# A change to a kernel

A Trainium2 kernel in raw Bass. Each change is traced through the code before it is run; then its result is given, and at the end why.

## The inputs

From the reference program:

~~~python
D_MODEL = 1024
BATCH = 1
SEQ = 512
DEPTH = 2
HEAD_DIM = 64
N_ATTN_HEADS = 8
ATTN_WIDTH = N_ATTN_HEADS * HEAD_DIM
DILATED_PATTERNS = ((128, 1), (512, 4), (2048, 16))
ROPE_THETA = 10000.0
NEG_INF = -1e30
N_DELTA_HEADS = 4
DELTA_DK = 128
DELTA_DV = 128
DELTA_K_WIDTH = N_DELTA_HEADS * DELTA_DK
DELTA_V_WIDTH = N_DELTA_HEADS * DELTA_DV
DELTA_CONV = 4
DELTA_CHUNK = 64
MIX_WIDTH = ATTN_WIDTH + DELTA_V_WIDTH
IN_COLS = 3 * ATTN_WIDTH + 2 * DELTA_K_WIDTH + 2 * DELTA_V_WIDTH + 2 * N_DELTA_HEADS
D_FF = 2816
FFN_CONV = 3
EPS = 1e-6
CHUNK = 64
POOL_WIDTH = D_MODEL // 2
POOL_WINDOWS = (2, 4, 8, 16)
N_POOL_GROUPS = len(POOL_WINDOWS)
POOL_GROUP = POOL_WIDTH // N_POOL_GROUPS
ATTN_WIDTH_2 = D_MODEL - POOL_WIDTH
N_HEADS = ATTN_WIDTH_2 // HEAD_DIM
ROPE_DIM = HEAD_DIM // 4
ROPE_THETA_2 = 500000.0
IDX_HEADS = 8
IDX_DIM = 64
IDX_ROPE_DIM = IDX_DIM // 4
TOPK_MAX = 256
Q_BLOCK = 64
D_FF_2 = 4 * D_MODEL
IN_WIDTH = sum(SPLITS)
def setup_inputs(seed=0):
    out = dict(first_inputs(seed))
    for name, value in second_inputs(seed + 1).items():
        if name != "x":
            out[name + "_2"] = value
    return out
def setup_inputs(seed=0):
    import zlib
    import numpy as np
    out = dict(_drawn_inputs(seed))
    spreads = {}
    factors = {'ffn_conv_b': 3.306,
     'g_pre_mix_2': 3.429,
     'pool_scale_2': 4.934,
     'g_post_mix_2': 4.716,
     'g_pre_ffn_2': 4.478,
     'g_post_ffn_2': 5.022}
    for name, (base, spread) in spreads.items():
        noise = np.random.default_rng([zlib.crc32(name.encode()), seed]).standard_normal(out[name].shape)
        drawn = base * np.exp(spread * noise) if base else spread * noise
        out[name] = __import__('jax').numpy.asarray(drawn.astype(out[name].dtype))
    for name, factor in factors.items():
        out[name] = (out[name] * factor).astype(out[name].dtype)
    return out
~~~

## The kernel

This version passes the check below. Parts that the changes do not touch are left out, as marked.

~~~python
from contextlib import ExitStack
import math
import numpy as np
import concourse.bass as bass
from concourse import mybir
F32 = mybir.dt.float32
F32R = mybir.dt.float32r
I32 = mybir.dt.int32
ALU = mybir.AluOpType
ACT = mybir.ActivationFunctionType
AX_X = mybir.AxisListType.X
P = 128
S = 512
D = 1024
KD = D // P
NT = S // P
# ... lines 17 to 21 left out
HD = 64
HN = 4
CH = 64
# ... lines 25 to 31 left out
HCH = 16
# ... lines 33 to 38 left out
GROUPS = (28 + 16 + 2 * NJ + KD, 21 + 16 + NH2 + KD * FCHUNKS)
# ... lines 40 to 50 left out
SQ_OUT = ((16, 32), (8, 24))
# ... lines 52 to 56 left out
HALVES_IN = 18
def mixer_order():
# ... lines 59 to 76 left out
        out += [("scaled", 1, 0)] * (k == 15) + [("tile", 1, 0)] * (k == 16) + [("gated", 1, 0)] * (k == 18)
    done = 0
# ... lines 79 to 85 left out
    for m, step in enumerate(scans[1]):
# ... lines 87 to 89 left out
        done = upto
    out += fill(HALVES_IN + 6) + [("scaled", 3, 0)]
    done = HALVES_IN + 6
# ... lines 93 to 152 left out
    at, o = {}, 0
    for n, w in table:
        at[n] = (o, w)
# ... lines 156 to 160 left out
def constants():
# ... lines 162 to 166 left out
    inv = (1.0 / (np.float32(10000.0) ** (np.arange(0, HD, 2, dtype=np.float32) / np.float32(HD)))).astype(np.float32)
# ... lines 168 to 171 left out
    count = ((dist >= 0) & (dist <= 128)).astype(np.float64) + ((dist >= 0) & (dist % 4 == 0)) + ((dist >= 0) & (dist % 16 == 0))
    put("count", np.where(count > 0, np.log(np.maximum(count, 1)), NEG))
    for name, half, rot in (("turn1", 32, 64), ("turn2", 8, 16)):
# ... lines 175 to 206 left out
        self.sem = ctx.enter_context(nc.semaphore(name))
        self.per, self.credit = per, credit
    def at(self, w, k):
        return self.credit + (LAYERS * self.per[0] if w.b else 0) + w.L * self.per[w.b] + k
# ... lines 211 to 213 left out
def build(nc, d):
    ctx = ExitStack()
    with ctx:
        def sb(name, shape, dt, c=ctx):
            return c.enter_context(nc.sbuf_tensor(name, shape, dt))
        def signal(name, first, second, credit=0):
            return Signal(ctx, nc, name, (first, second), credit)
        par = sb("par", [P, PAR_W], F32)
        root = sb("root", [P, 2, 4 * NT], F32)
# ... lines 223 to 226 left out
        hH = sb("hH", [P, KD, S], F32R)
# ... lines 228 to 231 left out
        sq = sb("sq", [P, 2, S], F32)
# ... lines 233 to 268 left out
        with ExitStack() as share:
            mT2 = sb("mT2", [P, KD, S], F32, share)
# ... lines 271 to 278 left out
        with ExitStack() as share:
# ... lines 280 to 282 left out
            v2 = sb("v2", [P, NT, S], F32, share)
# ... lines 284 to 291 left out
            iw = sb("iw", [P, NT, 8], F32, share)
# ... lines 293 to 306 left out
        bank = [ctx.enter_context(nc.psum_tensor(f"bank{i}", [P, S], F32)) for i in range(8)]
        ACC = bank[0:2]
        STAT = bank[2]
        DB = bank[0:3]
# ... lines 311 to 316 stand in the diff
            pair = y // 2
            return ((PT, OA), (STAT, TRO))[pair % 2 if pair < 14 else 0][y % 2]
        SIDE = (bank[5], bank[6])
        def cst(name, a=0, b=None):
            o, n = CAT[name]
            return const[:, o + a:o + (n if b is None else b)]
        def prm(w, name, a, b):
            o = (PA2 if w.b else PA1)[name][0]
            return par[:, o + a:o + b]
# ... lines 326 to 331 left out
        acc_free = [signal(f"acc_free{b}", GROUPS[0] // 2, (GROUPS[1] + 1 - b) // 2, 1) for b in range(2)]
        piece_ready = signal("piece_ready", *PIECES)
        piece_hi = signal("piece_hi", *PIECES)
        piece_lo = signal("piece_lo", *PIECES, 2)
# ... lines 336 to 350 stand in the diff
        acc_scaled = signal("acc_scaled", 12 + 2 * NJ, 0)
        par_loaded = signal("par_loaded", 16, 16)
        par_in = signal("par_in", 1, 1)
        gates_in = signal("gates_in", 1, 1)
# ... lines 355 to 403 left out
        const_rest = ctx.enter_context(nc.semaphore("const_rest"))
        x_in = [ctx.enter_context(nc.semaphore(f"x_in{q}")) for q in range(4)]
        pos_in = ctx.enter_context(nc.semaphore("pos_in"))
        rope_sin_in = ctx.enter_context(nc.semaphore("rope_sin_in"))
# ... lines 408 to 413 stand in the diff
            return ap[:, 0:HN * CH].rearrange("p (h c) -> p h c", c=CH)
        def state_of(c):
            return sq[:, c % 3 - 1, :].rearrange("p (h c) -> p h c", c=P) if c % 3 else state[:, :, :]
        def out_stat(t, i):
# ... lines 418 to 434 left out
        MN, SUM, RS = 0, 4, 8
        PTS = ((pt1[:, 0, :], pt1[:, 1, :], *(r[:, :, :].rearrange("p h c -> p (h c)") for r in xtb)),
               (pt2[:, 0, :], pt2[:, 1, :], turn2[:, 0, :], turn2[:, 1, :]))
        def bias_of(b, i):
            if b == 0:
                return cst("count", S - P * (i + 1), S)
# ... lines 441 to 472 left out
        def pre_weight(w, half, k):
            return prm(w, "preff", k, k + 1) if half else par_next[:, k:k + 1]
# ... lines 475 to 493 left out
        def half_bank(b, h, second):
            return (ACC if b else SC)[half_at(b, h, second)[0]]
# ... lines 496 to 514 left out
        MT = (mT1, mT2)
        SQ_SUM = (rstd, sq_sum2)
        block = ctx.enter_context(nc.Block())
        @block.sync
        def _(sp):
            sp.dma_start(const[:, 0:CONST_FIRST], d["const"][:, 0:CONST_FIRST]).then_inc(const_in, 16)
            def load(w, src, i2, s):
# ... lines 522 to 524 left out
                sp.dma_start(dst, src).then_inc(loaded[s].sem, 16)
# ... lines 526 to 530 left out
            def halves(w, name, first_unit, p):
                second, j = divmod(p - HALF_OF[w.b][0], 4)
                src = d[name][bass.ds(first_unit + 2 * j, 2), :, 512 * second:512 * second + 512]
# ... lines 534 to 556 left out
            sp.wait_ge(x_ready.sem, x_ready.at(Where(1, LAYERS), 0))
# ... lines 558 to 563 left out
        def _(pool):
# ... lines 565 to 592 left out
            def piece_low(w, n, src, dst, hi, shape=lambda ap: ap):
                pool.wait_ge(piece_hi.sem, piece_hi.at(w, n + 1))
                pool.tensor_tensor(dst, shape(src), hi.bitcast(F32), ALU.subtract).then_inc(piece_lo.sem, 1)
# ... lines 596 to 606 left out
            def level(w, t, l):
                pool.tensor_tensor(eb[t % 2][:, :, 0:CH], ab[t % 2][:, :, 0:CH],
                                   over_heads(cst("level", l * CH, l * CH + CH)), ALU.mult).then_inc(lt_ready.sem, 1)
# ... lines 610 to 613 left out
            for q in range(4):
                pool.wait_ge(x_in[q], 16)
                pool.nop().then_inc(x_ready.sem, 2)
# ... lines 617 to 669 left out
            for L in range(LAYERS):
# ... lines 671 to 676 left out
                for u in range(IN2):
# ... lines 678 to 680 left out
                    if j is not None and j < N_ROT[1]:
                        bk, a = acc_of(w, u)
                        pool.wait_ge(acc_free[bk].sem, acc_free[bk].at(w, a + 1))
# ... lines 684 to 718 left out
        def _(act):
            for ring in (w_hi, unit_done, *acc_free, sq_used, sc_read, turn_done, ix_used):
                act.nop().then_inc(ring.sem, ring.credit)
            def w_high(w, i2, s):
                act.wait_ge(loaded[s].sem, loaded[s].at(w, 16 * (i2 + 1)))
                act.wait_ge(unit_done.sem, unit_done.at(w, 2 * i2 + s - 1))
                act.activation(wH[:, s, :], raw[:, s, :], ACT.Copy).then_inc(w_hi.sem, 1)
            def high_of(w, p):
                if w.b and p == WPOOL:
                    act.wait_ge(loaded[p % 2].sem, loaded[p % 2].at(w, 16 * (p // 2 + 1)))
                    act.activation(pwH[:, :], raw[:, p % 2, 0:S], ACT.Copy).then_inc(w_hi.sem, 1)
# ... lines 730 to 733 left out
            def second_high(w, half):
                p = FIRST[w.b][half] + 1
                act.wait_ge(loaded[1].sem, loaded[1].at(w, 16 * (p // 2 + 1)))
                act.activation(second_of(w, half)[0], raw[:, 1, :], ACT.Copy).then_inc(w_hi.sem, 1)
            def third_high(w, half):
# ... lines 739 to 741 left out
                act.activation(wH[:, 1, :], raw[:, 0, :], ACT.Copy).then_inc(w_hi.sem, 1)
            def fourth_high(w, half):
                p = FIRST[w.b][half] + 3
                act.wait_ge(loaded[1].sem, loaded[1].at(w, 16 * (p // 2 + 1)))
                act.activation(fourth_of(w, half)[0], raw[:, 1, :], ACT.Copy).then_inc(w_hi.sem, 1)
# ... lines 747 to 749 left out
                act.wait_ge(unit_done.sem, unit_done.at(w, 2 * i2 + s + 1))
            def piece_high(w, n, src, dst, shape=lambda ap: ap):
                act.wait_ge(piece_ready.sem, piece_ready.at(w, n + 1))
                act.activation(dst, shape(src), ACT.Copy).then_inc(piece_hi.sem, 1)
# ... lines 754 to 762 stand in the diff
                first = w.b == 0 and type(w.L) is int and w.L == 0 and half == 0
                if not first:
                    third_high(w, half)
# ... lines 766 to 773 stand in the diff
                    third_high(w, half)
                fourth_high(w, half)
                act.wait_ge(sq_used.sem, sq_used.at(w, r0 + KD))
                act.activation(sq[:, 0, :], STAT[:, :], ACT.Copy).then_inc(parts_copied.sem, 1)
                act.wait_ge(norm_summed.sem, norm_summed.at(w, half + 1))
                act.activation(root[:, 0, 0:NT], STAT[:, 0:NT], ACT.Sqrt, bias=cst("eps"),
                               scale=1.0 / (32 * D)).then_inc(norm_root.sem, 1)
                if half == 0:
                    act.activation(par[:, :], par_next[:, :], ACT.Copy).then_inc(par_in.sem, 1)
# ... lines 783 to 786 left out
                act.activation(rstd[:, :], STAT[:, :], ACT.Copy).then_inc(rstd_ready.sem, 1)
            def turn_input(w, j, i2, s, bank_i, scale):
                unit_wait(w, i2, s)
                act.wait_ge(turn_done.sem, turn_done.at(w, j - 1))
                src = THIRD if 2 * i2 + s == 2 else ACC[bank_i]
                act.activation(turn_src(w.b, j), src[:, :], ACT.Copy,
                               scale=scale).then_inc(acc_free[bank_i].sem, 1)
            def attention(w, n):
                q, k, v, sc, _, ao, st, _, n0 = ATT[w.b]
                pt = PTS[w.b]
                if n < 32:
                    act.wait_ge(nmin.sem, nmin.at(w, n + 1))
                    wd = P * (att_step(n)[1] + 1)
                    act.activation(sc[:, n % 2, 0:wd], sc[:, n % 2, 0:wd], ACT.Exp,
                                   bias=st[:, MN + n % 4:MN + n % 4 + 1], scale=-1.0,
                                   accum_out=st[:, SUM + n % 4:SUM + n % 4 + 1]).then_inc(prob.sem, 1)
                m = n - 1
                if 0 <= m < 32:
# ... lines 805 to 808 left out
                    act.activation(pt[m % 4][:, 0:wd], PT[:, 0:wd], ACT.Copy).then_inc(pt_copied.sem, 1)
                if n % 8 == 2 and n >= 10:
# ... lines 811 to 814 left out
                    act.activation(ao, OA[:, :], ACT.Copy).then_inc(sum_copied.sem, 1)
                if w.b and n % 8 == 2 and n >= 10:
                    f = (n - 10) // 8
                    piece_high(w, N_ATT2 + f, piece[:, f % 2, :], att_place(w, f, hH), heads)
            def first_half(w, h):
                p, (bk, a) = HALF_OF[w.b][0] + h // 2, half_at(w.b, h, 0)
# ... lines 821 to 824 left out
                act.activation(MT[w.b][:, h, :], half_bank(w.b, h, 0)[:, :], ACT.Copy).then_inc(acc_free[bk].sem, 1)
                if h % 2:
                    high_of(w, p + 2)
            def second_halves(w):
                for h in range(KD):
# ... lines 830 to 842 stand in the diff
                act.wait_ge(gate_a.sem, gate_a.at(w, 1))
                act.activation(gcol(E1, E1 + 16), gcol(AX, AX + 16), ACT.Exp, scale=-1.0)
                act.activation(gv[:, EBV:EBV + 16].rearrange("p (t h) -> p t h", h=4),
                               gv[:, BA:BA + 32].rearrange("p (t c) -> p t c", c=8)[:, :, 0:4], ACT.Exp, scale=-1.0)
                act.activation(gcol(EA, EA + 4), prm(w, "alog", 0, 4), ACT.Exp)
                act.drain()
                act.activation(gcol(SP_, SP_ + 16), gcol(E1, E1 + 16), ACT.Ln, bias=cst("one"))
# ... lines 850 to 852 left out
            def rope_angles():
                act.wait_ge(rope_sin_in, 1)
                act.activation(rope2[:, 1, :], angles(2), ACT.Sin)
                act.activation(rope2[:, 0, :], angles(3), ACT.Sin, bias=cst("halfpi"), scale=-1.0)
# ... lines 857 to 860 left out
            for L in range(LAYERS):
                w = Where(0, L)
                norm(w, 0)
                for u in range(24):
                    slots = ATT_AT.get(u + 1, ())
                    if u < 12:
# ... lines 867 to 876 left out
                        continue
# ... lines 878 to 881 left out
                    act.activation(xconv(c), ACC[u % 2][:, :], ACT.Copy,
                                   scale=prm(w, "dconv", 4 * c + 3, 4 * c + 4)).then_inc(conv_in.sem, 1)
# ... lines 884 to 886 left out
                    act.wait_ge(acc_free[u % 2].sem, acc_free[u % 2].at(w, u // 2 + 1))
                    act.activation(tanh_of(c), xconv(c), ACT.Tanh, scale=0.5).then_inc(tanh_done.sem, 1)
# ... lines 889 to 893 left out
                for kind, a, k in ORDER:
# ... lines 895 to 898 left out
                    elif kind == "l2":
# ... lines 900 to 904 left out
                        act.activation(l2_stat(a), l2_stat(a), ACT.Exp, bias=cst(("qscale", "kscale")[a]),
                                       scale=-0.5).then_inc(l2_rstd.sem, 1)
                    elif kind == "piece":
# ... lines 908 to 911 left out
                        act.wait_ge(acc_free[a % 2].sem, acc_free[a % 2].at(w, 13 + a // 2))
# ... lines 913 to 923 left out
                    elif kind == "pre":
                        for t in (2 * a, 2 * a + 1):
                            e = ev_pre(t, k)
                            free = d_free[e % 3]
# ... lines 928 to 933 left out
                            elif k == 4:
                                act.activation(xb[t % 2][:, :, 0:CH], by_chunk(DB[e % 3]), ACT.Copy).then_inc(free.sem, 1)
                            elif k in (5, 8, 11, 14, 17):
                                act.activation(mb[t % 2][:, :, 0:CH], by_chunk(DB[e % 3]), ACT.Copy).then_inc(free.sem, 1)
                            elif k == 21:
                                act.activation(dv[:, :, t * P:t * P + P], heads(DB[e % 3][:, :]), ACT.Copy).then_inc(free.sem, 1)
                            elif k == 22:
                                for p0, src in ((0, DB[e % 3]), (CH, SIDE[t % 2])):
                                    last = act.activation(dk[:, :, t * P + p0:t * P + p0 + CH], by_chunk(src), ACT.Copy)
                                last.then_inc(free.sem, 1)
                    elif kind == "out":
# ... lines 945 to 951 left out
                        act.activation(out_stat(a, 1), out_stat(a, 1), ACT.Exp, scale=-0.5).then_inc(out_rstd.sem, 1)
# ... lines 953 to 958 left out
                def hidden_pair(i, q, banks=ACC, units=((0, 0), (1, 0)), late=False):
                    i2 = i * 2 + q + 18
                    for s in range(2):
# ... lines 962 to 965 left out
                        act.activation(mT1[:, 2 * q + s, :], banks[s][:, :], ACT.Identity,
                                       bias=prmd(w, "fbias", i * 4 + 2 * q + s),
                                       scale=prmd(w, "fconv", i * 12 + 6 * q + 3 * s + 2)).then_inc(glu_in.sem, 1)
# ... lines 969 to 971 left out
                        if s == 0:
                            act.wait_ge(acc_free[0].sem, acc_free[0].at(w, i2 + 5))
# ... lines 974 to 993 left out
            for L in range(LAYERS):
                w = Where(1, L)
                norm(w, 0)
                for u in range(IN2):
                    for y in (2 * pair + h for pair in IX_AT.get(u, ()) for h in range(2)):
# ... lines 999 to 1001 left out
                        act.activation(ir[:, y % 4, 0:wd], index_bank(y)[:, 0:wd], ACT.Relu,
                                       scale=HD ** -0.5).then_inc(ix_relu.sem, 1)
# ... lines 1004 to 1024 left out
                def hidden(c, i, s):
                    bk, n = (33 + s) % 2, N_HID2 + HCH * c + s
                    act.wait_ge(acc_free[bk].sem, acc_free[bk].at(w, i + 12 * c + 18 + s + 1))
                    act.wait_ge(piece_lo.sem, piece_lo.at(w, i * 2 + n - 1))
                    act.activation(piece[:, s, :], relu[:, s, :], ACT.Square).then_inc(piece_ready.sem, 1)
                    act.activation(hidH2[:, bass.ds(i * 2 + s, 1), :], relu[:, s, :],
                                   ACT.Square).then_inc(piece_hi.sem, 1)
                hidden(0, 0, 0)
                hidden(0, 0, 1)
                for c in range(FCHUNKS):
# ... lines 1035 to 1038 left out
                    for k in range(KD):
                        bk = (49 + k) % 2
                        next_high(w, k + 23 + 16 * c, 0)
                        if c == FCHUNKS - 1 and k == KD - 1:
                            second_high(next_layer(w), 0)
                        unit_wait(w, k + 23 + 16 * c, 1)
# ... lines 1045 to 1052 stand in the diff
        @block.vector
        def _(dve):
            def new_piece(w, n):
                dve.wait_ge(piece_lo.sem, piece_lo.at(w, n - 1))
            def low(w, half, k):
                dve.wait_ge(h_high.sem, h_high.at(w, KD * half + k + 1))
                dve.scalar_tensor_tensor(hL[:, k, :], x[:, k, :], pre_weight(w, half, k), hH[:, k, :].bitcast(F32),
# ... lines 1060 to 1073 stand in the diff
                if after:
                    lows(*after)
            def lows(w, half):
                for k in range(KD):
                    low(w, half, k)
                dve.wait_ge(norm_root.sem, norm_root.at(w, half + 1))
                dve.reciprocal(rtok[:, :], root[:, 0, 0:NT]).then_inc(norm_inv.sem, 1)
# ... lines 1081 to 1084 left out
            def sum_output(w, half, of_bank=None):
                r0 = SQ_OUT[w.b][half]
                for k in range(KD):
                    if of_bank:
                        of_bank(k)
                    if 1 <= k < KD - 1:
                        dve.wait_ge(sq_ready.sem, sq_ready.at(w, r0 + k + 1))
# ... lines 1092 to 1108 stand in the diff
                                         ALU.mult).then_inc(dn_act.sem, 1)
            def normalise(w, i, h):
                tile = (dq, dk)[i][:, h, :]
                dve.wait_ge(l2_rstd.sem, l2_rstd.at(w, 2 - i))
# ... lines 1113 to 1117 left out
            def norm_scales(w):
                dve.wait_ge(rstd_ready.sem, rstd_ready.at(w, 1))
                dve.wait_ge(par_in.sem, par_in.at(w, 1))
                source = (rope2[:, 0, :], rope2[:, 1, :]) if w.b else (cst("cos1"), cst("sin1"))
                for to, table in zip(rope_r(w.b), source):
# ... lines 1123 to 1126 left out
            def unit_scaled(w, u, out, sem, banks=ACC):
                dve.wait_ge(unit_done.sem, unit_done.at(w, u + 1))
                dve.tensor_tensor(out, banks[u % 2][:, :], rstd[:, :], ALU.mult).then_inc(sem, 1)
            def turn_finish(w, j):
# ... lines 1131 to 1133 left out
                if j < N_ROT[w.b]:
# ... lines 1135 to 1141 left out
                    dve.tensor_tensor(turn_dst(w.b, j), t1, t2, ALU.add).then_inc(turn_done.sem, 1)
                    dve.drain()
                else:
                    f = j - N_ROT[w.b]
                    dve.tensor_tensor(ATT[w.b][2][:, :, f * P:f * P + P], heads(SC[j % 2][:, :]),
                                      rtok[:, :].unsqueeze(2).broadcast_to([P, NT, P]),
                                      ALU.mult).then_inc(turn_done.sem, 1)
            def attention(w, n):
# ... lines 1150 to 1163 left out
                if 0 <= m < 32:
# ... lines 1165 to 1167 left out
                    dve.reciprocal(st[:, r:r + 1], st[:, SUM + c:SUM + c + 1]).then_inc(rsum.sem, 1)
# ... lines 1169 to 1177 left out
            def convolve(w, c):
                u = c + 12
                dve.wait_ge(conv_in.sem, conv_in.at(w, c + 1))
                for lag in (1, 2, 3):
                    last = dve.scalar_tensor_tensor(xconv(c)[:, lag:S], ACC[u % 2][:, 0:S - lag],
# ... lines 1183 to 1186 left out
                last.then_inc(acc_free[u % 2].sem, 1)
# ... lines 1188 to 1225 left out
            def delta_pre(w, t, k):
                e = ev_pre(t, k)
                full, psum, free = heads(DB[e % 3][:, :]), by_chunk(DB[e % 3]), d_free[e % 3].sem
# ... lines 1229 to 1235 left out
                if k == 0:
                    dve.wait_ge(gr_exp.sem, gr_exp.at(w, t + 1))
                    for p0 in (0, CH):
                        ch = slice(p0, p0 + CH)
                        last = dve.tensor_tensor(eb[t % 2][ch, :, 0:CH], DB[e % 3][ch, :].rearrange(
                            "p (h c) -> p h c", c=P)[:, :, ch],
                            cst("causal")[ch, :].unsqueeze(1).broadcast_to([CH, HN, CH]), ALU.add)
                    last.then_inc(free, 1)
                    dve.drain()
                    dve.tensor_tensor(E, E, per_head(tile4(SM, t), CH), ALU.subtract).then_inc(e_in.sem, 1)
                elif k == 1:
                    dve.wait_ge(e_ready.sem, e_ready.at(w, t + 1))
                    dve.tensor_tensor(A, psum, E, ALU.mult).then_inc(free, 1)
                elif k == 2:
                    dve.tensor_tensor(A, psum, A, ALU.mult).then_inc(free, 1)
                elif k == 3:
                    dve.tensor_tensor(qkT[:, t, :, 0:CH], psum, E, ALU.mult).then_inc(free, 1)
# ... lines 1253 to 1257 left out
                    dve.tensor_tensor(XT, over_heads(cst("unit")), E, ALU.subtract).then_inc(xt_ready.sem, 1)
                elif k in (6, 9, 12, 15):
                    dve.tensor_tensor(X, X, psum, ALU.subtract).then_inc(free, 1)
                elif k in (7, 10, 13, 16, 18):
                    dve.tensor_tensor(XT, XT, psum, ALU.subtract).then_inc(free, 1)
                elif k == 19:
                    dve.tensor_tensor(kdec[:, t, :, :], full, per_head(tile4(KD_, t)), ALU.mult)
                    dve.tensor_tensor(wide_a, full, per_head(tile4(BG, t)), ALU.mult)
                    dve.drain().then_inc(free, 1)
                elif k == 20:
                    dve.tensor_tensor(wide, full, per_head(tile4(HB, t)), ALU.mult).then_inc(free, 1)
# ... lines 1269 to 1322 left out
            for L in range(LAYERS):
# ... lines 1324 to 1326 left out
                for u in range(24):
# ... lines 1328 to 1332 left out
                    if u >= 12:
                        unit_scaled(w, u, ACC[u % 2][:, :], acc_scaled.sem)
# ... lines 1335 to 1354 left out
                for kind, a, k in ORDER:
                    if kind == "att":
                        attention(w, a)
                    elif kind == "zout":
                        unit_scaled(w, 24 + a, zT[:, a, :], acc_free[a % 2].sem, SC)
# ... lines 1360 to 1379 left out
                def hidden_pair(i, q, banks=ACC):
                    for s in range(2):
# ... lines 1382 to 1386 left out
                        for lag in (1, 2):
                            last = dve.scalar_tensor_tensor(
# ... lines 1389 to 1393 left out
                        last.then_inc(acc_free[s].sem, 1)
# ... lines 1395 to 1406 left out
            def index_score(w, y):
# ... lines 1408 to 1412 left out
                else:
                    dve.scalar_tensor_tensor(score, r, iw[:, i, h:h + 1], score, ALU.mult,
                                             ALU.add).then_inc(ix_used.sem, 1)
# ... lines 1416 to 1448 left out
            def pool_window(w, g):
                win = 2 << g
                u = pu[:, g % 2, :]
                unit_scaled(w, POOL_U + g, u, acc_free[(POOL_U + g) % 2].sem)
                dve.drain()
                src = u
                for step in range(g + 1):
# ... lines 1456 to 1459 left out
                    src = dst
                other = sc2[:, (g + 1) % 2, 0:win]
                dve.tensor_tensor(other, src[:, 0:win], cst("icnt", 0, win), ALU.mult)
                new_piece(w, N_PD2 + g)
                dve.scalar_tensor_tensor(piece[:, g % 2, :], src, 1.0 / win, u, ALU.mult, ALU.subtract)
# ... lines 1465 to 1467 left out
            for L in range(LAYERS):
# ... lines 1469 to 1495 left out
                def hidden(c, i, s, third=False):
                    bk = (33 + s) % 2
                    src = THIRD if third else ACC[bk]
                    dve.wait_ge(unit_done.sem, unit_done.at(w, i * 2 + 30 + 32 * c + s + 1))
                    dve.wait_ge(piece_hi.sem, piece_hi.at(w, i * 2 + N_HID2 + HCH * c + s - 1))
                    dve.scalar_tensor_tensor(relu[:, s, :], src[:, :], 0.0, rstd[:, :], ALU.max,
                                             ALU.mult).then_inc(acc_free[bk].sem, 1)
# ... lines 1503 to 1505 left out
                for c in range(FCHUNKS):
                    with dve.Fori(2 - 2 * c, HCH // 2) as i:
                        for s in range(2):
                            hidden(c, i, s)
# ... lines 1510 to 1516 stand in the diff
        def _(pe):
            pe.wait_ge(warm_in, 1)
            for _ in range(36):
                pe.matmul(WARM[:, 0:P], eb[0][:, 0, :], eb[0][:, 0, :], start=True, stop=True)
            pe.wait_ge(const_in, 16)
            ident = cst("ident")
            def unit(w, i2, s, bk, a2, tiles, rhs_hi, rhs_lo, first=True, last=True, pieces=None, w0=0, done=True,
                     out=None, between=(), whole=(0, 0), after={}, own=None):
                pe.wait_ge(w_lo.sem, w_lo.at(w, 2 * i2 + s + 1))
                if first and out is None:
                    pe.wait_ge(acc_free[bk].sem, acc_free[bk].at(w, a2))
                for k in range(tiles):
# ... lines 1529 to 1533 left out
                    for j, (wt, rhs) in enumerate(((hi, rhs_hi(k)), (lo, rhs_hi(k)), (hi, rhs_lo(k)))):
                        mm = pe.matmul((out or ACC[bk])[:, :], wt[:, c:c + P], rhs, start=first and k == 0 and j == 0,
                                       stop=last and k == tiles - 1 and j == 2)
                    for n, small in enumerate(between):
# ... lines 1538 to 1541 left out
                if done is None:
                    return mm
                mm.then_inc(unit_done.sem, 1)
            def h_hi(k):
                return hH[:, k, :]
            def h_lo(k):
                return hL[:, k, :]
            def token_sums(out, squares, **group):
# ... lines 1550 to 1562 stand in the diff
            def first_three(w, i2, banks, a2, half):
                for s in range(2):
                    pe.wait_ge(w_lo.sem, w_lo.at(w, 2 * i2 + s + 1))
                    pe.wait_ge(acc_free[banks[s]].sem, acc_free[banks[s]].at(w, a2[s]))
                three = (wH[:, 0, :], wL[:, 0, :]), second_of(w, half), (wH[:, 1, :], wL[:, 1, :])
                out = ACC[banks[0]], ACC[banks[1]], THIRD
                late = w.b == 0 and w.L == 0 and half == 0
                def high_step(k, u):
                    for j, wt in enumerate(three[u]):
                        pe.matmul(out[u][:, :], wt[:, k * P:k * P + P], hH[:, k, :], start=k == 0 and j == 0, stop=False)
# ... lines 1573 to 1600 left out
            def norm_parts(w, half):
                r0 = SQ_NORM[w.b][half]
                for k in range(KD):
                    pe.wait_ge(sq_ready.sem, sq_ready.at(w, r0 + k + 1))
                    q = 32 * (k % 4)
                    mm = pe.matmul(STAT[q:q + 32, :], cst("ones", 0, 32), MT[w.b][:, k, :], start=k < 4, stop=k >= 4)
                mm.then_inc(sq_used.sem, KD)
            def norm_sums(w, half):
                pe.wait_ge(parts_copied.sem, parts_copied.at(w, half + 1))
                add_token_sums(STAT, sq[:, 0, :], True, True).then_inc(norm_summed.sem, 1)
            def norm_scale(w, half):
                pe.wait_ge(norm_inv.sem, norm_inv.at(w, half + 1))
                spread_tokens(STAT, rtok).then_inc(norm_spread.sem, 1)
# ... lines 1614 to 1625 stand in the diff
                else:
                    pe.wait_ge(l2_copied.sem, l2_copied.at(w, c))
                pe.wait_ge(sq_ready.sem, sq_ready.at(w, 8 + c + 1))
                pe.matmul(STAT[:, :], cst("ones"), sq[:, c % 2, :], start=True, stop=True).then_inc(sq_used.sem, 1)
# ... lines 1630 to 1639 left out
            def turn(w, j):
                src = turn_src(w.b, j)
                bk, a = acc_of(w, unit_of_turn(w.b, j))
                pe.wait_ge(acc_free[bk].sem, acc_free[bk].at(w, a + 1))
                if j < N_ROT[w.b]:
                    pe.matmul(SC[j % 2][:, :], cst("turn2" if w.b else "turn1"), src, start=True,
                              stop=True).then_inc(turned.sem, 1)
                else:
                    for t in range(NT):
                        tr = pe.transpose(SC[j % 2][:, t * P:t * P + P], src[:, t * P:t * P + P], ident)
# ... lines 1650 to 1656 left out
            def narrow_turn(w):
                for t in range(NT):
                    tr = pe.matmul(OA[:, t * 8:t * 8 + 8], gates_place(w.b)[:, t * P:t * P + P], cst("fold"),
                                   start=True, stop=True)
                tr.then_inc(gates_done.sem, 1)
            def keep_warm(free, n):
                for _ in range(n):
                    pe.matmul(free[:, 0:P], cst("ones"), ident, start=True, stop=True)
# ... lines 1665 to 1676 left out
            def half_step(w, h, k, second):
                p, (bk, a) = HALF_OF[w.b][second] + h // 2, half_at(w.b, h, second)
                out = half_bank(w.b, h, second)
                if k == 0:
                    if h % 2 == 0:
                        pe.wait_ge(w_lo.sem, w_lo.at(w, p + 1))
                    pe.wait_ge(acc_free[bk].sem, acc_free[bk].at(w, a))
# ... lines 1684 to 1686 left out
                elif h == 0 and k == 0:
                    pe.wait_ge(piece_lo.sem, piece_lo.at(w, N_DN1 + NT if second else N_ATT1 + 4))
# ... lines 1689 to 1699 left out
            def gate_step(w, h, k):
                u = 24 + h
                if k == 0:
                    pe.wait_ge(w_lo.sem, w_lo.at(w, u + 1))
                    pe.wait_ge(sc_read.sem, sc_read.at(w, 32))
                    pe.wait_ge(acc_free[h % 2].sem, acc_free[h % 2].at(w, u // 2))
# ... lines 1706 to 1764 left out
            def delta_small(w):
                pe.wait_ge(g_ready.sem, g_ready.at(w, 1))
                for b in range(2):
                    pe.wait_ge(acc_free[b].sem, acc_free[b].at(w, 12))
# ... lines 1769 to 1777 left out
            def delta_pre(w, t, k):
# ... lines 1779 to 1799 left out
                for h in range(HN):
# ... lines 1801 to 1808 left out
                    for p0 in (0, CH):
                        ch, cols = slice(p0, p0 + CH), slice(t * P + p0, t * P + p0 + CH)
# ... lines 1811 to 1876 left out
            for L in range(LAYERS):
# ... lines 1878 to 1924 left out
                with pe.Fori(0, KD // 2) as i:
                    for m in range(2):
                        for u in range(3):
                            y = 3 * m + u
                            unit(w, i * 3 + 40 + y // 2, y % 2, m, i + 44, min(8, NJ - 8 * u),
                                 lambda k, u=u: hidH1[:, 8 * u + k, :], lambda k, u=u: hidL1[:, 8 * u + k, :],
                                 first=u == 0, last=u == 2, pieces=N_HID1 + 8 * u if m == 0 else None)
                output_sum(w, 1)
            with pe.Fori(0, LAYERS) as L:
# ... lines 1934 to 1964 left out
                for c in range(FCHUNKS):
# ... lines 1966 to 1968 left out
                    with pe.Fori(0, KD // 2) as i:
                        for m in range(2):
                            for s in range(2):
                                unit(w, i * 2 + 23 + 16 * c + m, s, (49 + m) % 2, i + 12 * c + 26 + m, KD,
                                     lambda k, s=s: hidH2[:, 8 * s + k, :], lambda k, s=s: hidL2[:, 8 * s + k, :],
                                     first=s == 0, last=s == 1,
# ... lines 1975 to 2037 left out
~~~

## The check

Each version is built for the chip and then run in the instruction-level simulator with its race detector on. The run must end, and the outputs must be finite and agree with the reference within bounds. A version can fail by a data race, a semaphore race, a deadlock, NaN or inf, wrong values, a read of memory that it has not written, or a refusal by the build. The simulator fills memory that was never written with NaN and refuses most reads of bytes that still belong to an earlier tile. The race detector takes semaphore waits and drains, with what follows from them, as order. Queue order serves between TensorE's matmuls and transposes, except in the row-tile case below; on another engine it does not order a compute instruction's write after an earlier compute instruction's read, whatever the distance. It also counts as data races, when nothing orders them, two engines on one PSUM bank and 32-partition quadrant, reads included; two matmuls from different row tiles of one tiling mode into one bank and quadrant; and two Pool instructions in which different Q7 cores both read or both write the same 16 partitions, the cores being counted from each operand's start partition. A wait on an engine's compute instruction covers its earlier compute instructions. Most reads of SBUF or PSUM bytes last written under another tensor's name are refused, padding included.

## Change 1, to the kernel above

~~~diff
--- before.py
+++ after.py
@@ -311,6 +311,8 @@
         SC = bank[3:5]
         PT, OA, TRO = bank[5:8]
         OSUM, R1, WARM = bank[5], bank[6], bank[4]
+        OSUMS = OSUM, bank[3]
+        R_FIRST, R_ALL = (bank[6], bank[4]), bank[3]
         THIRD, FOURTH = bank[5], bank[7]
         MIX = (bank[2], bank[7])
         def index_bank(y):
@@ -336,15 +338,19 @@
         sq_ready = signal("sq_ready", 40, 32)
         sq_used = signal("sq_used", 40, 32, 2)
         sq_summed = signal("sq_summed", 2, 2)
+        last_add = signal("last_add", 1, 2)
+        last_sq = signal("last_sq", 2, 2)
+        sums_half = signal("sums_half", 2, 2)
         parts_copied = signal("parts_copied", 2, 2)
         norm_summed = signal("norm_summed", 2, 2)
         norm_root = signal("norm_root", 2, 2)
         norm_inv = signal("norm_inv", 2, 2)
         norm_spread = signal("norm_spread", 2, 2)
         rstd_ready = signal("rstd_ready", 2, 2)
-        out_root = signal("out_root", 2, 2)
-        out_inv = signal("out_inv", 2, 2)
-        out_spread = signal("out_spread", 2, 2)
+        out_root = signal("out_root", 4, 4)
+        out_inv = signal("out_inv", 4, 4)
+        out_spread = signal("out_spread", 6, 6)
+        x_half = signal("x_half", 2, 2)
         x_ready = signal("x_ready", 2 * KD, 2 * KD, KD)
         h_high = signal("h_high", 2 * KD, 2 * KD)
         h_low = signal("h_low", 2 * KD, 2 * KD)
@@ -408,6 +414,7 @@
         rope_ready = ctx.enter_context(nc.semaphore("rope_ready"))
         stored = ctx.enter_context(nc.semaphore("stored"))
         warm_in = ctx.enter_context(nc.semaphore("warm_in"))
+        TOKENS = (slice(0, S // 2), slice(S // 2, S))
         def heads(ap):
             return ap.rearrange("p (h c) -> p h c", c=P)
         def by_chunk(ap):
@@ -754,9 +761,22 @@
             def square(w, r, s, src, scale=1.0):
                 act.wait_ge(sq_used.sem, sq_used.at(w, r - 1))
                 act.activation(sq[:, s, :], src, ACT.Square, scale=scale).then_inc(sq_ready.sem, 1)
+            def last_squares(w, half, src, ready, count):
+                r = SQ_OUT[w.b][half] + KD - 1
+                a, b = TOKENS
+                act.wait_ge(sq_used.sem, sq_used.at(w, r - 1))
+                if ready:
+                    act.wait_ge(last_add.sem, last_add.at(w, half + 1))
+                act.activation(sq[:, 1, a], src[:, a], ACT.Square).then_inc(last_sq.sem, 1)
+                if ready:
+                    act.wait_ge(ready.sem, count)
+                act.activation(sq[:, 1, b], src[:, b], ACT.Square).then_inc(sq_ready.sem, 1)
             def output_root(w, half):
+                act.wait_ge(sums_half.sem, sums_half.at(w, half + 1))
+                act.activation(root[:, 0, 0:NT // 2], OSUM[:, 0:NT // 2], ACT.Sqrt, bias=cst("eps"),
+                               scale=1.0 / D).then_inc(out_root.sem, 1)
                 act.wait_ge(sq_used.sem, sq_used.at(w, SQ_OUT[w.b][half] + KD))
-                act.activation(root[:, 0, 0:NT], OSUM[:, 0:NT], ACT.Sqrt, bias=cst("eps"),
+                act.activation(root[:, 0, NT // 2:NT], OSUMS[1][:, NT // 2:NT], ACT.Sqrt, bias=cst("eps"),
                                scale=1.0 / D).then_inc(out_root.sem, 1)
             def norm(w, half):
                 r0 = SQ_NORM[w.b][half]
@@ -766,8 +786,12 @@
                 if half == 0:
                     act.wait_ge(par_loaded.sem, par_loaded.at(w, 16))
                 for k in range(KD):
+                    cols = TOKENS[1] if k == 0 and not first else slice(0, S)
+                    if k == 0 and not first:
+                        act.wait_ge(x_half.sem, x_half.at(w, half))
+                        act.activation(hH[:, 0, TOKENS[0]], x[:, 0, TOKENS[0]], ACT.Copy, scale=pre_weight(w, half, 0))
                     act.wait_ge(x_ready.sem, x_ready.at(w, KD * (half - 1) + k + 1))
-                    act.activation(hH[:, k, :], x[:, k, :], ACT.Copy,
+                    act.activation(hH[:, k, cols], x[:, k, cols], ACT.Copy,
                                    scale=pre_weight(w, half, k)).then_inc(h_high.sem, 1)
                     act.activation(MT[w.b][:, k, :], x[:, k, :], ACT.Square).then_inc(sq_ready.sem, 1)
                 if first:
@@ -830,13 +854,19 @@
                     bk, a = half_at(w.b, h, 1)
                     if h == KD - 1:
                         second_high(w, 1)
+                    if h == KD - 1:
+                        last_squares(w, 0, MT[w.b][:, h, :], acc_free[bk], acc_free[bk].at(w, a + 1))
+                        continue
                     act.wait_ge(acc_free[bk].sem, acc_free[bk].at(w, a + 1))
                     square(w, SQ_OUT[w.b][0] + h, h % 2, MT[w.b][:, h, :])
                     if h % 2 and h < KD - 1:
                         high_of(w, HALF_OF[w.b][1] + h // 2 + 2)
             def out_unit(w, k, s, j2, half, bank_i):
                 unit_wait(w, j2, s)
-                square(w, SQ_OUT[w.b][half] + k, k % 2, ACC[bank_i][:, :])
+                if k == KD - 1:
+                    last_squares(w, half, ACC[bank_i][:, :], None, 0)
+                else:
+                    square(w, SQ_OUT[w.b][half] + k, k % 2, ACC[bank_i][:, :])
                 act.activation(MT[w.b][:, k, :], ACC[bank_i][:, :], ACT.Copy)
                 act.drain().then_inc(acc_free[bank_i].sem, 1)
             def gate_functions(w):
@@ -1045,8 +1075,12 @@
                         if c == 0:
                             act.activation(mT2[:, k, :], ACC[bk][:, :], ACT.Copy).then_inc(acc_free[bk].sem, 1)
                         else:
-                            act.wait_ge(acc_free[bk].sem, acc_free[bk].at(w, k // 2 + 12 * c + 26 + k % 2 + 1))
-                            square(w, SQ_OUT[1][1] + k, k % 2, mT2[:, k, :])
+                            freed = acc_free[bk].at(w, k // 2 + 12 * c + 26 + k % 2 + 1)
+                            if k == KD - 1:
+                                last_squares(w, 1, mT2[:, k, :], acc_free[bk], freed)
+                            else:
+                                act.wait_ge(acc_free[bk].sem, freed)
+                                square(w, SQ_OUT[1][1] + k, k % 2, mT2[:, k, :])
                         if c == 0 or k < KD - 1:
                             next_high(w, k + 23 + 16 * c, 1)
                 output_root(w, 1)
@@ -1060,14 +1094,23 @@
                                          ALU.mult, ALU.subtract).then_inc(h_low.sem, 1)
             def residual(w, half, name, after):
                 m = MT[w.b]
-                dve.wait_ge(out_root.sem, out_root.at(w, half + 1))
-                dve.reciprocal(root[:, 1, 0:NT], root[:, 0, 0:NT]).then_inc(out_inv.sem, 1)
-                dve.wait_ge(out_spread.sem, out_spread.at(w, half + 1))
+                for part in range(2):
+                    tok = slice(NT // 2 * part, NT // 2 * part + NT // 2)
+                    dve.wait_ge(out_root.sem, out_root.at(w, 2 * half + part + 1))
+                    dve.reciprocal(root[:, 1, tok], root[:, 0, tok]).then_inc(out_inv.sem, 1)
                 if after and after[1] == 0:
                     dve.wait_ge(par_loaded.sem, par_loaded.at(after[0], 16))
-                for k in range(KD):
-                    scaled = OSUM[:, :] if k == 0 else m[:, k, :]
-                    dve.scalar_tensor_tensor(scaled, m[:, k, :], prm(w, name, k, k + 1), R1[:, :],
+                for part, cols in enumerate(TOKENS):
+                    dve.wait_ge(out_spread.sem, out_spread.at(w, 3 * half + part + 1))
+                    dve.scalar_tensor_tensor(OSUM[:, cols], m[:, 0, cols], prm(w, name, 0, 1),
+                                             R_FIRST[part][:, cols], ALU.mult, ALU.mult)
+                dve.drain()
+                for cols, done in zip(TOKENS, (x_half, x_ready)):
+                    dve.tensor_tensor(x[:, 0, cols], x[:, 0, cols], OSUM[:, cols], ALU.add).then_inc(done.sem, 1)
+                dve.wait_ge(out_spread.sem, out_spread.at(w, 3 * half + 3))
+                for k in range(1, KD):
+                    scaled = m[:, k, :]
+                    dve.scalar_tensor_tensor(scaled, m[:, k, :], prm(w, name, k, k + 1), R_ALL[:, :],
                                              ALU.mult, ALU.mult)
                     dve.drain()
                     dve.tensor_tensor(x[:, k, :], x[:, k, :], scaled, ALU.add).then_inc(x_ready.sem, 1)
@@ -1092,17 +1135,24 @@
                         first = sq[:, 0, :] if k == 1 else SQ_SUM[w.b][:, :]
                         dve.tensor_tensor(SQ_SUM[w.b][:, :], first, sq[:, k % 2, :],
                                           ALU.add).then_inc(sq_used.sem, 2 if k == 1 else 1)
-                        dve.drain()
-                dve.drain().then_inc(sq_summed.sem, 1)
+                        if k < KD - 2:
+                            dve.drain()
+                        else:
+                            dve.drain().then_inc(sq_summed.sem, 1)
+            def add_out(w, half, k, bank_, free):
+                m = MT[w.b]
+                if k < KD - 1:
+                    dve.tensor_tensor(m[:, k, :], m[:, k, :], bank_[:, :], ALU.add).then_inc(free.sem, 1)
+                else:
+                    for cols, done in zip(TOKENS, (last_add, free)):
+                        dve.tensor_tensor(m[:, k, cols], m[:, k, cols], bank_[:, cols], ALU.add).then_inc(done.sem, 1)
             def add_half(w, h):
                 p, (bk, a) = HALF_OF[w.b][1] + h // 2, half_at(w.b, h, 1)
-                m = MT[w.b]
                 if h % 2:
                     dve.wait_ge(unit_done.sem, unit_done.at(w, p + 1))
                 else:
                     dve.wait_ge(half_done.sem, half_done.at(w, 4 + h // 2 + 1))
-                dve.tensor_tensor(m[:, h, :], m[:, h, :], half_bank(w.b, h, 1)[:, :],
-                                  ALU.add).then_inc(acc_free[bk].sem, 1)
+                add_out(w, 0, h, half_bank(w.b, h, 1), acc_free[bk])
             def silu(w, c):
                 dve.wait_ge(tanh_done.sem, tanh_done.at(w, c + 1))
                 dve.scalar_tensor_tensor((dq, dk, dv)[c // 4][:, c % 4, :], tanh_of(c), 1.0, xconv(c), ALU.add,
@@ -1510,7 +1560,7 @@
                 def add_chunk(k):
                     bk = (49 + k) % 2
                     dve.wait_ge(unit_done.sem, unit_done.at(w, 46 + 32 * (FCHUNKS - 1) + 2 * k + 2))
-                    dve.tensor_tensor(mT2[:, k, :], mT2[:, k, :], ACC[bk][:, :], ALU.add).then_inc(acc_free[bk].sem, 1)
+                    add_out(w, 1, k, ACC[bk], acc_free[bk])
                 sum_output(w, 1, add_chunk)
                 residual(w, 1, "postff", layer_after(w))
         @block.tensor
@@ -1550,13 +1600,13 @@
                 for t in range(NT):
                     mm = pe.matmul(out(t), squares[:, t * P:t * P + P], cst("ones", 0, 1), **group)
                 return mm
-            def add_token_sums(bank_, squares, first, last):
-                for t in range(NT):
+            def add_token_sums(bank_, squares, first, last, tiles_=range(NT)):
+                for t in tiles_:
                     mm = pe.matmul(bank_[:, t:t + 1], squares[:, t * P:t * P + P], cst("ones", 0, 1),
-                                   start=first and t == 0, stop=last and t == NT - 1)
+                                   start=first and t == tiles_[0], stop=last and t == tiles_[-1])
                 return mm
-            def spread_tokens(bank_, inv):
-                for t in range(NT):
+            def spread_tokens(bank_, inv, tiles_=range(NT)):
+                for t in tiles_:
                     mm = pe.matmul(bank_[:, t * P:t * P + P], inv[:, t:t + 1].broadcast_to([P, P]), ident,
                                    start=True, stop=True)
                 return mm
@@ -1614,12 +1664,18 @@
             def output_sum(w, half):
                 r0 = SQ_OUT[w.b][half]
                 pe.wait_ge(sq_summed.sem, sq_summed.at(w, half + 1))
-                add_token_sums(OSUM, SQ_SUM[w.b], True, False)
+                tiles_ = range(NT // 2), range(NT // 2, NT)
+                for part in range(2):
+                    add_token_sums(OSUMS[part], SQ_SUM[w.b], True, False, tiles_[part])
+                pe.wait_ge(last_sq.sem, last_sq.at(w, half + 1))
+                add_token_sums(OSUM, sq[:, 1, :], False, True, tiles_[0]).then_inc(sums_half.sem, 1)
                 pe.wait_ge(sq_ready.sem, sq_ready.at(w, r0 + KD))
-                add_token_sums(OSUM, sq[:, (KD - 1) % 2, :], False, True).then_inc(sq_used.sem, 1)
-                pe.wait_ge(out_inv.sem, out_inv.at(w, half + 1))
-                spread_tokens(R1, root[:, 1, :]).then_inc(out_spread.sem, 1)
-                keep_warm(WARM, 10)
+                add_token_sums(OSUMS[1], sq[:, 1, :], False, True, tiles_[1]).then_inc(sq_used.sem, 1)
+                for part in range(2):
+                    pe.wait_ge(out_inv.sem, out_inv.at(w, 2 * half + part + 1))
+                    spread_tokens(R_FIRST[part], root[:, 1, :], tiles_[part]).then_inc(out_spread.sem, 1)
+                spread_tokens(R_ALL, root[:, 1, :]).then_inc(out_spread.sem, 1)
+                keep_warm(STAT, 3)
             def l2_sum(w, c):
                 if c == 0:
                     pe.wait_ge(rstd_ready.sem, rstd_ready.at(w, 1))
~~~

### Trace

1. The hunks, in order.
- Names: `OSUMS` = banks 5 and 3, `R_FIRST` = banks 6 and 4, `R_ALL` = bank 3.
- Signals: `last_add` (1,2); `last_sq`, `sums_half`, `x_half` (2,2); `out_root` and `out_inv` go to 4 per layer, `out_spread` to 6.
- `TOKENS`: columns 0:256 and 256:512.
- ScalarE: `last_squares` writes `sq[:, 1, :]` in halves; `output_root` writes `root[:, 0, 0:2]`, then `2:4`.
- ScalarE `norm`: `hH[:, 0, :]` in halves, the first after `x_half`.
- ScalarE `second_halves`, `out_unit` and the chunk loop call `last_squares` for tile 7.
- VectorE `residual`: two reciprocals, tile 0 in halves, tiles 1 to 7 with `R_ALL`.
- VectorE `sum_output`: `sq_summed` moves to k = 6; `add_out` splits tile 7.
- TensorE: tile ranges in the sum and spread helpers; `output_sum` in halves; `keep_warm(STAT, 3)` instead of bank 4.

2. Counts per half. `out_root`: ScalarE increments twice, VectorE waits `2 * half + part + 1`, giving 1, 2, then 3, 4. `out_inv`: VectorE twice, TensorE waits the same numbers. `out_spread`: two `R_FIRST` spreads and one `R_ALL`; the waits are `3 * half + part + 1` and `3 * half + 3`, giving 1, 2, 3, then 4, 5, 6. Declared 4, 4 and 6 agree for both blocks.

3. `last_add` is declared 1 for block 0 and 2 for block 1. In block 0 only `add_half(w, 7)` reaches it, because half 1 goes through `out_unit` with `ready` None. In block 1 both `add_half(w, 7)` and `add_chunk(7)` do. The waits `last_add.at(w, half + 1)` are 1, and 1 then 2. These agree. `last_sq` and `sums_half` have one increment per half everywhere.

4. `x_half`: `norm` waits `x_half.at(w, half)`. Block 0, layer 0, half 0 is `first` and skips it. Half 1 waits 1, which the half 0 residual supplies. Layer 1, half 0 waits 2, the total of layer 0. Block 1, layer 0 waits `LAYERS * 2`. `x_ready` still gets eight increments, the first now from the second half of tile 0.

5. Does `last_squares` overwrite `sq[:, 1, :]` early? With r0 the group's base, r = r0 + 7 and the wait is for r0 + 6 uses beyond the credit. VectorE gives 2 at k = 1, then one each at 2, 3, 4, 5: six, so tile 5, the former owner of slot 1, is consumed. The rule equals that of `square`. `sq_used` totals 2 + 5 + 1 = 8, as `output_root` expects.

6. Moving `sq_summed` to k = 6 removes VectorE's drain after tile 7. Who relied on it? `residual` reads `m[:, 7, :]`, written by `add_out`. Its second half increments `free`; ScalarE waits that, squares, increments `sq_ready`; TensorE sums and increments `sq_used`; ScalarE takes the root and increments `out_root`; VectorE waits that before any read of `m`. The order is carried by semaphores, which matters because the Trainium skill's VectorE page says the pipeline flush alone does not make a same-engine read safe. Tile 6 is covered by the drain that carries `sq_summed`.

7. With `sq_summed` earlier, TensorE writes bank 3 while VectorE may be adding tile 7. In block 0, half 0, `half_bank` is `SC[...]`, banks 3 and 4. Is tile 7 in bank 3? That would be a PSUM conflict. The body of `half_at` is left out. The printed `GROUPS[0] = 28 + 16 + ...` puts 28 groups before the halves, and alternation then gives bank index h % 2: tile 6 in bank 3, tile 7 in bank 4. Tile 6's read is before the drain of `sq_summed`. Bank 4 is written only after the second `out_inv`, which follows the tile 7 add. In block 1 the half banks are banks 0 and 1, as are the chunk banks. No conflict follows from the printed lines.

8. Accumulation. Bank 5 gets columns 0 and 1, bank 3 columns 2 and 3; each bank has one start, at `t == tiles_[0]`, and the second column overwrites where the bit is clear. The later pass adds. The Trainium skill's PSUM page says a start clears the bits of the whole bank; the two open groups sit in different banks, and nothing else starts in either between. `keep_warm` comes after.

9. Does the spread to bank 3 overwrite sums still being read? ScalarE reads `OSUMS[1][:, 2:4]`, increments `out_root` to 2, VectorE inverts and increments `out_inv` to 2, and TensorE waits that before `R_FIRST[1]` and, behind it, `R_ALL`. Closed.

10. Bank pairs in the residual. VectorE's first product reads bank 6 and writes bank 5, while TensorE may write bank 4, then 3, then `STAT`. Part 1 reads bank 4 after spread 2; tiles 1 to 7 read bank 3 after spread 3, when TensorE is in bank 2. ScalarE's read of bank 5 for the first root precedes `out_root` 1. Columns written in `R_FIRST[part]` are tiles 0–1 and 2–3, exactly `TOKENS[part]`. Each VectorE instruction has one PSUM tensor input, so the zero-read warning of that page does not apply.

11. When is bank 5 reused? `THIRD` is bank 5, written in `first_three` from `hH[:, 0, :]`. Its waits are partly left out; `h_high` for tile 0 comes only after `x_ready`, hence after both `OSUM` reads. Banks 3 and 4 are next written by turns, whose inputs need all eight tiles of h and so all `R_ALL` reads. A `keep_warm` in unseen lines cannot be judged.

12. `keep_warm(STAT, 3)`: can ScalarE or VectorE be reading bank 2? TensorE has waited the second `out_inv`, which covers earlier VectorE instructions, and through `out_root` earlier ScalarE ones. `norm_parts` then starts afresh in each quadrant on the same queue.

13. `norm`: ScalarE writes `hH[:, 0, 0:256]` after `x_half`. Former readers are TensorE matmuls, VectorE `low` and Pool piece subtraction. TensorE ended its reads before `out_spread`; Pool's reads reached TensorE by `piece_lo`; VectorE's own are earlier than `x_half`. ScalarE reads columns 0:256 of x while VectorE writes 256:512. The `h_high` increment is on the second activation, which covers the first. `MT[:, 0, :]` is rewritten only after `x_ready`, past the drain behind VectorE's reads of it.

14. `root`: ScalarE writes `root[:, 0, 2:4]` while VectorE reads `0:2`, and VectorE writes `root[:, 1, 2:4]` while TensorE reads `0:2`: disjoint. The next half's rewrite follows spread 3 on VectorE.

15. `out_unit` for tile 7: ScalarE copies `MT` after the squares but before `output_root`, so `out_root` covers the copy. `k == KD - 1` needs an integer k; `sq[:, k % 2, :]` is indexed with it directly. Deadlock: tile 7's add needs only `sq_ready` of tile 6, and ScalarE's tile 7 wait needs only that add. No cycle appears.

16. The riskiest new access is TensorE's early sum in bank 3 during VectorE's tile 7 add; the drain with `sq_summed` after tile 6, and tile 7's place in bank 4, close it as far as is printed. No fault was found; the remaining risk is in `half_at` and the omitted norm lines. The forecast is a pass.

Verdict before the run: it passes the check (chance of passing: 82 in 100).

### Result

The version passed the check. It also gave the right result on a Trainium2 chip.

## Why change 1 passed

A near version failed with a data race:

~~~text
PsumBankConflict: PSUM bank conflict (core 0): DVE READ(bank6) and the earlier PE WRITE(bank6) both use PSUM bank 6, partitions 0-31, and nothing orders them: the earlier instruction is PE instruction #2029 and engine DVE is only synchronized with PE instructions through #2027.
Prior Instruction I-12009 :  PE Matmult out=[dt.float32@bank6_set+384:[[512, 128], [1, 128]]] in=[dt.float32@const_set:[[2720, 128], [1, 128]], dt.float32@root_set+19:[[32, 128], [0, 128]]] start_tensor_calc=True stop_tensor_calc=True tile_size=(128, 128) tile_position=(0, 0)  update:S[out_spread]++1
[cut]
~~~

From that version to this one (the hunks that bear on the fault; 2 others are left out):

~~~diff
--- before.py
+++ after.py
@@ -313,4 +313,5 @@
         OSUM, R1, WARM = bank[5], bank[6], bank[4]
         OSUMS = OSUM, bank[3]
+        R_FIRST, R_ALL = (bank[6], bank[4]), bank[3]
         THIRD, FOURTH = bank[5], bank[7]
         MIX = (bank[2], bank[7])
@@ -349,5 +350,5 @@
         out_root = signal("out_root", 4, 4)
         out_inv = signal("out_inv", 4, 4)
-        out_spread = signal("out_spread", 4, 4)
+        out_spread = signal("out_spread", 6, 6)
         x_half = signal("x_half", 2, 2)
         x_ready = signal("x_ready", 2 * KD, 2 * KD, KD)
~~~

The easiest place to break is the first product of `residual`, which now starts on the first half of the tokens while TensorE still spreads the second half. It reads `R_FIRST[part][:, cols]`, with `R_FIRST, R_ALL = (bank[6], bank[4]), bank[3]`. After `out_spread` reaches `3 * half + 1` VectorE reads bank 6, and TensorE's remaining spreads write banks 4 and 3. The bank 4 read waits `3 * half + 2`; the bank 3 reads wait `3 * half + 3`, after which TensorE's `keep_warm(STAT, 3)` is in bank 2.

The near version's spread and product lines are not printed. By the message its second spread wrote bank 6, which is `R1`, and VectorE read bank 6 ordered only through TensorE instruction #2027, two before the spread's last matmul, #2029; that is where a first spread of two tiles would end. The message names that pair: a VectorE read of bank 6 and a TensorE matmul into `bank6` at +384, the last 128 columns, carrying `out_spread`++. The message does not give the columns that VectorE read, but disjoint columns would not help: the rule goes by bank and 32-partition quadrant, as the check and the Trainium skill's PSUM page both state. VectorE's order there ends at #2027, so nothing orders its read after the rest of the writes to that bank. Giving each half its own bank, and the whole spread a third, removes the conflict.

The trace in hindsight. The forecast was right. Step 10 decided it: it pairs each VectorE read with the bank TensorE may then write, the point on which the near version failed. Step 2's counts, six `out_spread` increments per layer against waits 1 to 6, recount correctly.

Step 11 is wrong for half 0 in saying that banks 3 and 4 are next written by turns: the printed `output_sum(w, 1)` writes both before the next layer's turns. It does so only after half 1's `sq_summed`, which VectorE increments after its half 0 reads of those banks, so no hazard follows. Step 15's "only" leaves out the printed `unit_done` wait before the tile 7 add and the `sq_used` wait in `last_squares`. No printed line contradicts the other steps. Step 7 rests on the left-out `half_at` and infers tile 7's bank from alternation; steps 11 and 13 rest partly on left-out waits and readers of `hH`. The pass settles those doubts for the simulator's checks, and the chip run gave the right result; neither prints the left-out lines.

To carry over. When a PSUM result is split so that a consumer starts on the first columns while TensorE still writes the rest, check that the parts lie in different banks or quadrants; waits that cover each part's columns do not order the bank.
